# A change to a kernel

A Trainium2 kernel in raw Bass. Each change is traced through the code before it is run; then its result is given, and at the end why.

## The inputs

From the reference program:

~~~python
D_MODEL = 1024
BATCH = 1
SEQ = 256
DEPTH = 1
MEM_LEN = 256
EPS = 1e-6
DA_HEADS = 4
DA_QK_DIM = 64
DA_V_DIM = 2 * DA_QK_DIM
DA_WIDTH = DA_HEADS * DA_V_DIM
QK_WIDTH = DA_HEADS * 2 * DA_QK_DIM
POOL_WINDOWS = (2, 4, 8, 16)
POOL_GROUPS = len(POOL_WINDOWS)
POOL_WIDTH = D_MODEL - DA_WIDTH
POOL_GROUP_DIM = POOL_WIDTH // POOL_GROUPS
MIX_WIDTH = DA_WIDTH + POOL_WIDTH
IN_WIDTH = 2 * QK_WIDTH + DA_WIDTH + POOL_WIDTH
ROPE_THETA = 500000.0
ROPE_DIM = DA_QK_DIM // 4
BLOCK_Q = 128
X_HEADS = 4
X_HEAD_DIM = D_MODEL // X_HEADS
D_FF = -(-(8 * D_MODEL) // (3 * 256)) * 256
DEPTH_2 = 2
RET_HEADS = 4
RET_DK = 128
RET_DV = 128
RET_CHUNK = 128
ROPE_BASE = 10000.0
NSA_HEADS = 8
NSA_KV_GROUPS = 2
NSA_HPG = NSA_HEADS // NSA_KV_GROUPS
NSA_HD = 64
CMP_BLOCK = 32
CMP_STRIDE = 16
SLC_BLOCK = 64
N_SELECT = 8
FORCED_LOCAL = 2
FORCE_BONUS = 1.0e4
WINDOW = 512
Q_BLOCK = 128
HGRN_HEADS = 8
HGRN_DK = D_MODEL // HGRN_HEADS
HGRN_DV = D_MODEL // HGRN_HEADS
HGRN_CHUNK = 64
def setup_inputs(seed=0):
    out = dict(first_inputs(seed))
    for name, value in second_inputs(seed + 1).items():
        if name != "x":
            out[name + "_2"] = value
    return out
def setup_inputs(seed=0):
    import zlib
    import numpy as np
    out = dict(_drawn_inputs(seed))
    spreads = {}
    factors = {'lambda_k1': 2.851,
     'lambda_q2': 3.004,
     'g_subln': 4.361,
     'g_mix_post': 3.166,
     'g_x_pre': 3.662,
     'g_x_post': 11.748,
     'g_ffn_pre': 9.649,
     'g_ffn_post': 20.283,
     'cmp_pos_k_2': 33.501,
     'cmp_w1_k_2': 3.064,
     'cmp_w2_k_2': 2.983,
     'cmp_pos_v_2': 18.45,
     'hgrn_norm_g_2': 67.453,
     'norm_mix_g_2': 2.974,
     'norm_ffn_g_2': 7.033}
    for name, (base, spread) in spreads.items():
        noise = np.random.default_rng([zlib.crc32(name.encode()), seed]).standard_normal(out[name].shape)
        drawn = base * np.exp(spread * noise) if base else spread * noise
        out[name] = __import__('jax').numpy.asarray(drawn.astype(out[name].dtype))
    for name, factor in factors.items():
        out[name] = (out[name] * factor).astype(out[name].dtype)
    return out
~~~

## The kernel

This version passes the check below. Parts that the changes do not touch are left out, as marked.

~~~python
import math
from contextlib import ExitStack
import numpy as np
import concourse.bass as bass
from concourse import mybir
ALU = mybir.AluOpType
ACT = mybir.ActivationFunctionType
AX = mybir.AxisListType.X
F32 = mybir.dt.float32
F32R = mybir.dt.float32r
I32 = mybir.dt.int32
P = 128
D = 1024
S = 256
NT = S // P
KT = D // P
# ... lines 17 to 21 left out
UNIT = 2048
RING = 4
# ... lines 24 to 33 left out
BASE = {}
N_UNITS = 0
for _name, _n in PHASES:
    BASE[_name] = N_UNITS
# ... lines 38 to 43 left out
PAIRS = {"out": (2, 3, 0, 1), "xo": (0, 1, 2, 3), "eo": (2, 3, 0, 1), "oo": (0, 1, 2, 3)}
# ... lines 45 to 54 left out
POW_COL = {}
_at = 0
for _name in POWS:
    POW_COL[_name] = slice(_at, _at + POW_N.get(_name, 1))
    _at += POW_N.get(_name, 1)
N_POW = _at
# ... lines 61 to 68 left out
GAIN = {}
# ... lines 70 to 85 left out
def build(nc, stream, x_in, mem_in, pos_in, gains_in, rows_in, consts_in, poolm_in, wpool_in, retm_in,
# ... lines 87 to 89 left out
    def sem(name):
        if name not in sems:
            sems[name] = ctx.enter_context(nc.semaphore(name))
        return sems[name]
    def sb(stack, name, shape, dt=F32):
        return stack.enter_context(nc.sbuf_tensor("s_" + name, shape, dt))
    with ctx:
        raw = sb(ctx, "raw", [P, RING, UNIT])
        whi = sb(ctx, "whi", [P, RING, UNIT], F32R)
        wlo = sb(ctx, "wlo", [P, RING, UNIT], F32R)
        xn = sb(ctx, "xn", [P, NT, D])
        y = sb(ctx, "y", [P, NT, D])
        sb(ctx, "x2_pad", [P, 16])
        x2 = sb(ctx, "x2", [P, KT, 2 * S], F32R)
        xTh, xTl = x2[:, :, 0:S], x2[:, :, S:2 * S]
        cst = sb(ctx, "cst", [P, N_CONST])
        gains = sb(ctx, "gains", [P, N_GAIN])
        gb = sb(ctx, "gb", [P, D])
        ms = sb(ctx, "ms", [P, N_POW])
        rstd = sb(ctx, "rstd", [P, N_POW])
# ... lines 110 to 112 left out
        rb = sb(ctx, "rb", [P, S])
# ... lines 114 to 118 left out
        def gain(name, k=0):
            a, _ = GAIN[name]
# ... lines 121 to 152 left out
        sg = sb(f_, "sg", [P, 2, 512])
        hb = sb(f_, "hb", [P, 2, 512])
# ... lines 155 to 160 left out
        nqT = sb(b_, "nqT", [P, 4, S])
# ... lines 162 to 191 left out
        c_ = ExitStack()
        qd = sb(c_, "qd", [P, 8, S])
        kd = sb(c_, "kd", [P, 8, S])
        fT = sb(c_, "fT", [P, 8 * S])
        tot = sb(c_, "tot", [P, 8 * S // 2 + 8 * S // 4])
        vh = sb(c_, "vh", [P, NT, D])
        gh = sb(c_, "gh", [P, NT, D])
# ... lines 199 to 205 stand in the diff
        c_.close()
        GT = ctx.enter_context(nc.psum_tensor("GT", [P, 4, 512], F32))
        DD = ctx.enter_context(nc.psum_tensor("D", [P, 4, 512], F32))
        G, TB = [GT[:, i, :] for i in range(2)], [GT[:, 2 + i, :] for i in range(2)]
        DB = [DD[:, i, :] for i in range(4)]
        hi_ready, lo_ready, unit_done = sem("hi_ready"), sem("lo_ready"), sem("unit_done")
        landed = [sem(f"raw_landed{i}") for i in range(RING)]
        bank_read = [sem("bank_read0"), sem("bank_read1")]
        ms_ready, rstd_ready = sem("ms_ready"), sem("rstd_ready")
        NORMS = [("g_mix_pre", "x0", None), ("g_mem", "mem", None), ("g_x_pre", "x1", 1),
                 ("g_ffn_pre", "x2", 2), ("mix0", "e0", 3), ("ffn0", "f0", 4), ("mix1", "o0", 5),
                 ("ffn1", "f1", 6)]
        def halves(ap):
            return ap.rearrange("p (a b) -> p a b", a=2)
        def same_rows(ap, n):
            return ap.rearrange("p (a b) -> p a b", a=1).broadcast_to([ap.shape[0], n, ap.shape[-1]])
# ... lines 222 to 225 left out
        def bank(u):
            base = max(b for b in BASE.values() if b <= u)
            return (u - base) % 2
        def pow_at(name):
            return POWS.index(name)
# ... lines 231 to 233 left out
        def norm_banks(n):
            if n == 2:
                return [DB[2], DB[3], TB[0], TB[1]]
            ph = {3: "xo", 4: "dn0", 5: "eo", 6: "dn1", 7: "oo"}.get(n)
# ... lines 238 to 240 left out
        def wait_sum(eng, ph, c):
            if c < 3:
                eng.wait_ge(sem("sum_done"), 3 * list(SUMS).index(ph) + c + 1)
            else:
                eng.wait_ge(unit_done, sum_at(ph, N_OF[ph] - 1) + 1)
# ... lines 246 to 252 left out
        def chunk(t_, c):
            return t_[:, c // 2, 512 * (c % 2):512 * (c % 2) + 512]
        block = ctx.enter_context(nc.Block())
        @block.sync
        def _(sp):
            for t in range(NT):
                sp.dma_start(xn[:, t, :], x_in[t * P:(t + 1) * P, :]).then_inc(sem(f"x_in{t}"), 16)
            for i in range(4):
                sp.dma_start(raw[:, 0, 512 * i:512 * i + 512], stream[0, :, 512 * i:512 * i + 512])\
                    .then_inc(sem(f"first_in{i}"), 16)
            for j in range(1, RING):
                sp.dma_start(raw[:, j, :], stream[j, :, :]).then_inc(landed[j], 16)
                if j == 1:
                    sp.dma_start(cst[:, CONST_FIRST:], consts_in[:, CONST_FIRST:]).then_inc(sem("cst_in"), 16)
            with sp.Fori(1, N_UNITS // RING) as i:
                for j in range(RING):
                    sp.wait_ge(lo_ready, i * RING + (j - RING + 1))
                    sp.dma_start(raw[:, j, :], stream[bass.ds(i * RING + j, 1), :, :]
                                 .rearrange("a p n -> p (a n)")).then_inc(landed[j], 16)
# ... lines 272 to 279 stand in the diff
        @block.gpsimd
        def _(pool):
            pool.wait_ge(sem("cst_first_in"), 16)
            def power(name):
                c, n = POW_COL[name], POW_N.get(name, 1)
                pool.wait_ge(ms_ready, pow_at(name) + 1)
                nc.gpsimd.tensor_tensor(rstd[:, c], ms[:, c], const("half")[:, 0:n],
                                        ALU.pow).then_inc(rstd_ready, 1)
            def load_row(r, version):
                pool.wait_ge(sem("x_part"), 4 * version)
                pool.dma_start(gb[:], rows_in[r, :].partition_broadcast(P)).then_inc(sem("gb_in"), 16)
# ... lines 291 to 300 left out
            pool.dma_start(gb[:], rows_in[0, :].partition_broadcast(P)).then_inc(sem("gb_in"), 16)
# ... lines 302 to 331 left out
            pool.wait_ge(sem("x_part"), 4 * 5)
# ... lines 333 to 341 left out
        def _(act):
            def split(u, i=None):
# ... lines 344 to 347 left out
                if u >= RING:
                    act.wait_ge(unit_done, k * RING + (u - RING + 1))
# ... lines 350 to 352 left out
            def norm_squares(n, src, scratch, version=None, parts=range(4)):
                for c in parts:
                    if version is not None:
                        act.wait_ge(sem("x_part"), 4 * (version - 1) + c + 1)
                    if n == 0 and c % 2 == 0:
                        act.wait_ge(sem(f"x_in{c // 2}"), 16)
                    nc.scalar.activation(scratch(c), chunk(src, c), ACT.Square, scale=D ** -0.5,
                                         accum_out=ss[:, 16 + c:17 + c]).then_inc(sem("norm_sq"), 1)
            def norm_hi(n, dst, kts=range(KT)):
                for kt in kts:
                    if kt % 2 == 0:
                        act.wait_ge(sem("norm_tr"), 4 * n + kt // 2 + 1)
                    nc.scalar.activation(dst[:, kt, :], halves(norm_banks(n)[kt // 2][:])[:, kt % 2, :], ACT.Copy,
                                         scale=gain(NORMS[n][0], kt)).then_inc(sem("norm_hi"), 1)
            def rb_copy(n):
                act.wait_ge(sem("rb_spread"), n - 2)
                nc.scalar.activation(rb[:], DB[3][:, 0:S], ACT.Copy).then_inc(sem("rb_ready"), 1)
# ... lines 370 to 376 left out
            def evac_rows(u, dst, col, func=ACT.Copy):
                act.wait_ge(unit_done, u + 1)
                for t in range(NT):
                    ins = nc.scalar.activation(dst[:, t, :], halves(G[bank(u)][:])[:, t, :], func,
                                               scale=col[:, t:t + 1])
                ins.then_inc(bank_read[bank(u)], 1)
            def evac(u, dst, func=ACT.Copy, scale=1.0):
                act.wait_ge(unit_done, u + 1)
                nc.scalar.activation(dst, halves(G[bank(u)][:]), func, scale=scale)\
                    .then_inc(bank_read[bank(u)], 1)
            def rope_raw(j, u, buf, which):
                act.wait_ge(unit_done, u + 1)
# ... lines 389 to 395 left out
            def post_squares(ph):
                for c in range(4):
                    wait_sum(act, ph, c)
                    scale = D ** -0.5
                    if ph == "dn0":
                        act.wait_ge(sem("up_scale"), 1)
                        scale = up_scale[:, c // 2:c // 2 + 1]
# ... lines 403 to 407 left out
            def mlp(f):
                u0, p0 = BASE[f"gu{f}"], f * (GU // 2)
                def pair(q, i=None):
                    k = 0 if i is None else i
                    act.wait_ge(sem("gate_sum"), k * 2 + (p0 + q + 1))
                    nc.scalar.activation(sg[:, q % 2, :], sg[:, q % 2, :], ACT.Silu).then_inc(sem("silu_made"), 1)
# ... lines 414 to 416 left out
                    dst = hTh[:, 2 * q:2 * q + 2, :] if i is None else hTh[:, bass.ds(i * 4 + 2 * q, 2), :]
# ... lines 418 to 438 left out
            def evac_scaled(u, dst):
                act.wait_ge(unit_done, u + 1)
                act.wait_ge(rstd_ready, pow_at("x0.1") + 1)
                for t in range(NT):
                    ins = nc.scalar.activation(dst[:, t, :], halves(G[bank(u)][:])[:, t, :], ACT.Copy,
                                               scale=rstd[:, POW_COL[f"x0.{t}"]])
                ins.then_inc(bank_read[bank(u)], 1)
# ... lines 446 to 469 left out
            for g in range(4):
                if g % 2 == 0:
                    act.wait_ge(sem("pool_mix"), g // 2 + 1)
                nc.scalar.activation(xTh[:, 4 + g, :], halves(DB[2 + g // 2][:])[:, g % 2, :], ACT.Copy,
                                     scale=gain("pool_scale", g)).then_inc(sem("pool_hi"), 1)
# ... lines 475 to 477 left out
            def exps(s):
                kend = P * (s % 2 + 1)
                act.wait_ge(sem("da_max"), s + 1)
                for m in range(2):
                    ins = nc.scalar.activation(sm[:, s % 2, m, 0:kend], sm[:, s % 2, m, 0:kend], ACT.Exp,
                                               bias=small[:, 8 + 2 * (s % 2) + m:9 + 2 * (s % 2) + m],
                                               scale=0.125,
# ... lines 485 to 517 left out
            for hp in range(2):
                act.wait_ge(sem("da_T"), hp + 1)
                nc.scalar.activation(xTh[:, 2 * hp:2 * hp + 2, :], halves(DB[hp][:]), ACT.Copy,
                                     scale=small[:, 20:21]).then_inc(sem("da_hi"), 1)
# ... lines 522 to 533 left out
            def x_exp(h):
                act.wait_ge(sem("x_max"), h + 1)
                for t in range(NT):
                    ins = nc.scalar.activation(px[:, h % 2, t, :], halves(DB[h % 2][:])[:, t, :], ACT.Exp,
                                               bias=small[:, 24 + 2 * (h % 2) + t:25 + 2 * (h % 2) + t],
                                               scale=xq_scale[:, t:t + 1],
# ... lines 540 to 581 left out
            act.wait_ge(bank_read[bank(u0 + 2)], bank_reads(u0 + 3)[bank(u0 + 2)])
# ... lines 583 to 588 left out
            act.wait_ge(bank_read[bank(u0 + 3)], bank_reads(u0 + 4)[bank(u0 + 3)])
# ... lines 590 to 595 left out
            act.wait_ge(unit_done, u0 + 6)
# ... lines 597 to 599 left out
            for t in range(NT):
                nc.scalar.activation(vsw[:, t, :], G[t][:, 0:256], ACT.Copy, scale=e0[:, t:t + 1])\
                    .then_inc(bank_read[bank(u0 + 4 + t)], 1)
# ... lines 603 to 641 left out
            nc.scalar.activation(pc[:], pc[:], ACT.Exp, scale=0.125).then_inc(sem("cmp_exp"), 1)
# ... lines 643 to 671 left out
                                     on[:].rearrange("p (t b two) n -> p b t two n", t=NT, two=2)[:, hp],
                                     ACT.Square).then_inc(sem("gn_sq"), 1)
            split(u0 + 13 + RING)
# ... lines 675 to 681 stand in the diff
            mlp(1)
            norm(6, BASE["dn1"] + DN - 1, 3)
            u0 = BASE["od"]
            o0 = rstd[:, POW_COL["o0.0"].start:POW_COL["o0.1"].stop]
            for j in range(8):
# ... lines 687 to 690 left out
                if j % 4 < 2:
                    nc.scalar.activation(qd[:, 2 * k:2 * k + 2, :], qd[:, 2 * k:2 * k + 2, :], ACT.Silu)\
# ... lines 693 to 703 left out
            def hg_hi(b):
                act.wait_ge(sem("hg_T"), b + 1)
                dst = ah if b < 2 else xTh
                nc.scalar.activation(dst[:, 2 * b:2 * b + 2, :], halves(DB[b][:]), ACT.Copy,
                                     scale=gain("hgrn")).then_inc(sem("hg_hi"), 1)
# ... lines 709 to 726 left out
            split(u0 + 15 + RING)
            hg_hi(2)
            hg_hi(3)
# ... lines 730 to 736 stand in the diff
            def link(ins):
                chain[0] += 1
                ins.then_inc(sem("dve_chain"), 1)
                dve.wait_ge(sem("dve_chain"), chain[0])
            def split(u, i=None):
                if u >= N_UNITS:
                    return
                k = 0 if i is None else i
                dve.wait_ge(hi_ready, k * RING + (u + 1))
                n = KT * NG_COLS if u == NG_UNIT else UNIT
                nc.vector.tensor_tensor(wlo[:, u % RING, 0:n], raw[:, u % RING, 0:n],
                                        whi[:, u % RING, 0:n], ALU.subtract).then_inc(lo_ready, 1)
# ... lines 749 to 755 left out
            def norm_mean(n, name, t):
                dve.wait_ge(sem("norm_sq"), 4 * n + 2 * t + 2 if n else 4)
                tile_mean(name, t, 16)
            def mem_scaled(t):
                dve.wait_ge(rstd_ready, pow_at(f"mem.{t}") + 1)
                nc.vector.tensor_scalar(y[:, t, :], y[:, t, :], rstd[:, POW_COL[f"mem.{t}"]], None, ALU.mult)\
                    .then_inc(sem("mem_scaled"), 1)
            def norm_lo(n, dst_h, dst_l, kts=range(KT)):
                for kt in kts:
                    if kt % 2 == 0:
                        dve.wait_ge(sem("norm_hi"), KT * n + kt + 2)
                    nc.vector.scalar_tensor_tensor(
                        dst_l[:, kt, :], halves(norm_banks(n)[kt // 2][:])[:, kt % 2, :], gain(NORMS[n][0], kt),
                        dst_h[:, kt, :], ALU.mult, ALU.subtract).then_inc(sem("xT_ready"), 1)
            def scaled_rstd(dst, name, factor):
                dve.wait_ge(rstd_ready, pow_at(name + ".1") + 1)
                return nc.vector.tensor_scalar(dst, rstd[:, POW_COL[name + ".0"].start:POW_COL[name + ".1"].stop],
                                               factor, None, ALU.mult)
            def norm_rest(n, last, between=None):
                name = NORMS[n][1]
                norm_lo(n, xTh, xTl)
                norm_mean(n, name, 0)
                norm_mean(n, name, 1)
                split(last - 1 + RING)
# ... lines 780 to 790 stand in the diff
                sin = sinT if which == "_a" else rsin
                link(nc.vector.tensor_tensor(halves(buf[:, j % 2, :]), halves(buf[:, j % 2, :]),
                                             same_rows(sin[:], 2), ALU.mult))
                nc.vector.tensor_tensor(dst, dst, halves(buf[:, j % 2, :]), ALU.add)\
                    .then_inc(sem("rope_done" + which), 1)
            def rope_cos(j, u, dst, which):
                dve.wait_ge(sem("rope_raw" + which), j + 1)
                cos = cosT if which == "_a" else rcos
                nc.vector.tensor_tensor(dst, halves(G[bank(u)][:]), same_rows(cos[:], 2), ALU.mult)\
                    .then_inc(bank_read[bank(u)], 1)
            def post_norm(k0, ph, name):
                o = sum_banks(ph)
                g = [gb[:, 512 * (c % 2):512 * (c % 2) + 512] for c in range(4)]
                def gained(c):
                    dve.wait_ge(sem("post_sq"), 4 * k0 + c + 1)
                    if ph == "dn0":
                        ins = nc.vector.scalar_tensor_tensor(chunk(y, c), o[c][:], rstd[:, POW_COL[f"x2.{c // 2}"]],
                                                             g[c], ALU.mult, ALU.mult)
                    else:
                        ins = nc.vector.tensor_tensor(chunk(y, c), o[c][:], g[c], ALU.mult)
                    if c % 2:
                        link(ins)
                def update(c):
                    k = POW_COL[f"{name}.{c // 2}"]
                    dve.wait_ge(rstd_ready, pow_at(f"{name}.{c // 2}") + 1)
                    nc.vector.scalar_tensor_tensor(chunk(xn, c), chunk(y, c), rstd[:, k], chunk(xn, c),
                                                   ALU.mult, ALU.add).then_inc(sem("x_part"), 1)
                dve.wait_ge(sem("gb_in"), 16 * (k0 + 1))
                gained(0)
                dve.wait_ge(sem("post_sq"), 4 * k0 + 2)
                tile_mean(name, 0, 24)
                gained(1)
                update(0)
                gained(2)
                update(1)
                dve.wait_ge(sem("post_sq"), 4 * k0 + 4)
                tile_mean(name, 1, 24)
# ... lines 828 to 834 stand in the diff
                        ins = nc.vector.tensor_tensor(chunk(xn, c), sum_banks(ph)[c][:], chunk(xn, c), ALU.add)
                    else:
                        ins = nc.vector.scalar_tensor_tensor(chunk(xn, c), sum_banks(ph)[c][:],
# ... lines 838 to 844 stand in the diff
                    split(BASE[ph] + j + RING)
            def mlp(f):
                u0, p0 = BASE[f"gu{f}"], f * (GU // 2)
                def both_halves(dst, b):
                    return nc.vector.reduce_sum(halves(dst), b.rearrange("p f (a s) -> p f s a", a=2), AX)
                def pair(q, i=None):
                    k = 0 if i is None else i
                    gate, up = gate_up_banks(q)
                    dve.wait_ge(unit_done, k * 4 + (u0 + 2 * q + 1))
                    both_halves(sg[:, q % 2, :], gate).then_inc(sem("gate_read"), 1)
                    if i is None and q == 0:
# ... lines 856 to 860 left out
                    dve.wait_ge(unit_done, k * 4 + (u0 + 2 * q + 2))
                    if i is not None or p0 + q >= 2:
                        dve.wait_ge(sem("h_hi"), k * 2 + (p0 + q - 1))
                    both_halves(hb[:, q % 2, :], up).then_inc(sem("up_sum"), 1)
# ... lines 865 to 871 left out
                    nc.vector.tensor_tensor(hTl[:, at_, :], halves(hb[:, q % 2, :]), hTh[:, at_, :],
                                            ALU.subtract).then_inc(sem("h_lo"), 1)
# ... lines 874 to 881 left out
            nc.vector.memset(gb[:, 0:512], 0.0).then_inc(sem("warm_in"), 1)
# ... lines 883 to 944 left out
            for j in range(4):
# ... lines 946 to 948 left out
                if j == 3:
                    for g in range(4):
                        if g % 2 == 0:
                            dve.wait_ge(sem("pool_hi"), g + 2)
                        nc.vector.scalar_tensor_tensor(xTl[:, 4 + g, :], halves(DB[2 + g // 2][:])[:, g % 2, :],
                                                       gain("pool_scale", g), xTh[:, 4 + g, :], ALU.mult,
                                                       ALU.subtract).then_inc(sem("pool_lo"), 1)
# ... lines 956 to 1015 left out
            dve.wait_ge(rstd_ready, pow_at("subln") + 1)
# ... lines 1017 to 1019 left out
            for hp in range(2):
                dve.wait_ge(sem("da_hi"), hp + 1)
                nc.vector.scalar_tensor_tensor(xTl[:, 2 * hp:2 * hp + 2, :], halves(DB[hp][:]),
                                               small[:, 20:21], xTh[:, 2 * hp:2 * hp + 2, :], ALU.mult,
                                               ALU.subtract).then_inc(sem("da_lo"), 1)
# ... lines 1025 to 1049 left out
            def x_lo(h):
                dve.wait_ge(sem("x_hi"), h + 1)
                nc.vector.tensor_tensor(xTl[:, 2 * h:2 * h + 2, :], halves(DB[2 + h % 2][:]),
                                        xTh[:, 2 * h:2 * h + 2, :], ALU.subtract).then_inc(sem("x_lo"), 1)
# ... lines 1054 to 1071 left out
            norm_rest(3, BASE["xo"] + 3)
            scaled_rstd(up_scale, "x2", D ** -0.5).then_inc(sem("up_scale"), 1)
            mlp(0)
            post_norm(2, "dn0", "p_ffn")
# ... lines 1076 to 1082 stand in the diff
            evac_scaled(u0 + 2, halves(braw[:, 0, :]))
            split(u0 + 1 + RING)
            evac_scaled(u0 + 3, halves(braw[:, 1, :]))
            dve.wait_ge(sem("kc_out"), 1)
            dve.wait_ge(sem("cmps_in"), 16)
            for half in range(2):
                r = slice(64 * half, 64 * half + 64)
# ... lines 1090 to 1101 left out
            nc.vector.tensor_tensor(rcos[:], rcos[:], rb[:], ALU.mult).then_inc(sem("ret_tables"), 1)
            nc.vector.tensor_tensor(rsin[:], rsin[:], rb[:], ALU.mult).then_inc(sem("ret_tables"), 1)
# ... lines 1104 to 1143 left out
            def n_lo(hp):
                dve.wait_ge(sem("n_hi"), hp + 1)
                nc.vector.tensor_tensor(nl[:, hp, :], n_out_bank(hp), nh[:, hp, :],
                                        ALU.subtract).then_inc(sem("n_lo"), 1)
# ... lines 1148 to 1233 left out
            def ret_scaled(hp):
                dve.wait_ge(rstd_ready, pow_at(f"gn{hp}") + 1)
                nc.vector.tensor_tensor(by_pair[:, hp], by_pair[:, hp], spread(rstd[:, POW_COL[f"gn{hp}"]]),
# ... lines 1237 to 1244 stand in the diff
            n_lo(3)
            ret_copy(0)
            ret_decay(2)
# ... lines 1248 to 1260 left out
            ret_lo(0)
            ret_lo(1)
            split(BASE["eo"] + RING)
            split(BASE["eo"] + 1 + RING)
            add_sum("eo")
            norm_rest(5, BASE["eo"] + 3)
            mlp(1)
            add_sum("dn1", "f0")
# ... lines 1269 to 1275 stand in the diff
            norm_rest(6, BASE["dn1"] + DN - 1, first_hg)
            scaled_rstd(vh_scale, "o0", DK_HG ** -0.5).then_inc(sem("vh_scale"), 1)
            t_of = {1: fT[:], 2: tot[:, 0:1024], 4: tot[:, 1024:1536], 8: tot[:, 0:256],
                    16: tot[:, 1024:1152], 32: tot[:, 0:64], 64: tot[:, 1024:1056]}
            def merge(idx, hg):
                dve.wait_ge(sem(f"hg_prod{hg}"), idx + 1)
                q4, k4 = qd[:, 4 * hg:4 * hg + 4, :], kd[:, 4 * hg:4 * hg + 4, :]
                if idx == 0:
                    nc.vector.tensor_tensor(q4, q4, fT[:, 1024 * hg:1024 * hg + 1024]
# ... lines 1285 to 1301 left out
            def keep(idx, hg):
                half, g4 = P // 2, slice(4 * hg, 4 * hg + 4)
# ... lines 1304 to 1312 left out
                else:
                    blocks = at[:, g4, :, :].rearrange("p h t n -> p (h t) n")
                    for part in range(2):
                        k = slice(half * part, half * part + half)
                        dst, mask = blocks[k, :, k], same_rows(hgm[k, idx, k], 2 * 4)
                        src = DB[2 * hg + idx % 2][k, :]
                        if idx == 0:
                            src = src.rearrange("p (a n) -> p a n", a=8)
                        else:
                            s = LEVELS[idx - 1]
                            dst = dst.rearrange("p a (b two s) -> p a b two s", two=2, s=s)[:, :, :, 1, :]
                            mask = mask.rearrange("p a (b two s) -> p a b two s", two=2, s=s)[:, :, :, 1, :]
                            src = src[:, 0:256].rearrange("p (a b s) -> p a b s", a=8, s=s)
                        ins = nc.vector.copy_predicated(dst, mask, src)
                ins.then_inc(sem(f"hg_kept{hg}"), 1)
            def hg_lo(b):
                dve.wait_ge(sem("hg_hi"), b + 1)
                dst, high = (al, ah) if b < 2 else (xTl, xTh)
# ... lines 1331 to 1346 left out
            def hg_scaled(half):
                k = POW_COL[f"hg{half}"]
                dve.wait_ge(rstd_ready, pow_at(f"hg{half}") + 1)
                dve.wait_ge(sem("hg_gated"), 2 * half + 2)
# ... lines 1351 to 1390 left out
            hg_lo(3)
            sum_splits("oo")
            add_sum("oo")
# ... lines 1394 to 1408 stand in the diff
                (sh, sl), (mh, ml) = stat, mov
                nc.tensor.matmul(out_, sh, mh, start=start, stop=False)
                nc.tensor.matmul(out_, sh, ml, start=False, stop=False)
                return nc.tensor.matmul(out_, sl, mh, start=False, stop=stop)
            def wait_unit(u, i=None):
                k = 0 if i is None else i
                pe.wait_ge(lo_ready, k * RING + (u + 1))
            def wait_bank(u):
                n = bank_reads(u)[bank(u)]
                if n > 0:
                    pe.wait_ge(bank_read[bank(u)], n)
            def columns(u, act_h, act_l, ready=None):
                hi = whi[:, u % RING, :].rearrange("p (k n) -> p k n", k=KT)
                lo = wlo[:, u % RING, :].rearrange("p (k n) -> p k n", k=KT)
                for f in range(2):
                    for kt in range(KT):
                        if ready is not None and f == 0:
                            pe.wait_ge(ready[0], ready[1] + max(kt + 1, 2))
# ... lines 1427 to 1430 left out
            def wide_columns(u, o):
                hi = whi[:, u % RING, :].rearrange("p (k n) -> p k n", k=KT)
                lo = wlo[:, u % RING, :].rearrange("p (k n) -> p k n", k=KT)
# ... lines 1434 to 1445 left out
            def values_and_gates(u):
                n, c = 256 + NG_COLS, UNIT * (u % RING)
                hi, lo = (w[:].rearrange("p r n -> p (r n)")[:, c:c + KT * n].rearrange("p (k n) -> p k n", n=n)
# ... lines 1449 to 1456 left out
                ins.then_inc(unit_done, 2)
            def rows(u, act_h, act_l, ready=None, o=None, between=None):
                hi = whi[:, u % RING, :].rearrange("p (k n) -> p k n", k=KT)
                lo = wlo[:, u % RING, :].rearrange("p (k n) -> p k n", k=KT)
                for t in range(NT):
                    if between is not None and t == 1:
                        between()
                    for kt in range(KT):
                        if ready is not None and t == 0:
                            pe.wait_ge(ready[0], ready[1] + kt + 1)
# ... lines 1467 to 1470 left out
            def unit(u, kind, act_h=None, act_l=None, **kw):
# ... lines 1472 to 1475 left out
                kind(u, act_h, act_l, **kw).then_inc(unit_done, 1)
            def late_kv(j, between=None):
                wait_unit(LATE_UNIT[j])
                rows(LATE_UNIT[j], memTh, memTl, o=late_kv_bank(j), between=between).then_inc(unit_done, 1)
# ... lines 1480 to 1491 left out
            def first_unit():
                hi, lo = (w[:, 0, :].rearrange("p (k n) -> p k n", k=KT) for w in (whi, wlo))
# ... lines 1494 to 1496 left out
                for i in range(5):
                    if i < 4:
                        pe.wait_ge(sem("norm_hi"), 2 * i + 2)
# ... lines 1500 to 1506 left out
                    if i >= 1:
                        pe.wait_ge(sem("xT_ready"), 2 * i)
# ... lines 1509 to 1516 left out
                ins.then_inc(unit_done, 1)
            def second_unit(u):
                hi, lo = (w[:, u % RING, :].rearrange("p (k n) -> p k n", k=KT) for w in (whi, wlo))
# ... lines 1520 to 1533 left out
                ins.then_inc(unit_done, 1)
# ... lines 1535 to 1543 left out
            def chunk_transposes(n, c):
                o, t = norm_banks(n), c // 2
                pe.wait_ge(sem("x_part"), 4 * (NORMS[n][2] - 1) + c + 1)
                for kt in range(4 * (c % 2), 4 * (c % 2) + 4):
                    col = S * (kt % 2) + P * t
# ... lines 1549 to 1579 stand in the diff
                for kt in range(KT):
                    pe.wait_ge(sem("xT_ready"), KT * n + max(kt + 1, 2))
                    for f in range(2):
                        c = slice(P * f, P * f + P)
                        ins = passes(G[bank(u)][:, S * f:S * f + S], (hi[:, kt, c], lo[:, kt, c]),
                                     (xTh[:, kt, :], xTl[:, kt, :]), kt == f == 0, kt == KT - 1 and f == 1)
                ins.then_inc(unit_done, 1)
            def rb_spread(n):
                name = NORMS[n][1]
                pe.wait_ge(rstd_ready, pow_at(name + ".1") + 1)
# ... lines 1590 to 1593 left out
            def sum_unit(ph, j, act_h=None, act_l=None, first=None, late=False, n=None, between={}, scores=None):
                act_h = xTh if act_h is None else act_h
                act_l = xTl if act_l is None else act_l
                u, last = sum_at(ph, j), N_OF[ph] - 1
                wait_unit(u)
                hi = whi[:, u % RING, :].rearrange("p (k n) -> p k n", k=2)
                lo = wlo[:, u % RING, :].rearrange("p (k n) -> p k n", k=2)
                if first is None:
                    first = 2 * (PAIRS[ph][j] if ph in PAIRS else j)
                for b, o in enumerate(sum_banks(ph)):
                    c, w = slice(P * (b // 2), P * (b // 2) + P), slice(512 * (b % 2), 512 * (b % 2) + 512)
                    if n is not None and b == 3:
                        chunk_transposes(n, 0)
                    if b in between:
                        between[b]()
                    if scores is not None and b >= 2:
                        pe.wait_ge(sem(scores), b + 1)
                    if late and SUMS[ph][b][0] == "G":
# ... lines 1612 to 1617 stand in the diff
                        ins.then_inc(sem("sum_done"), 1)
                ins.then_inc(unit_done, 1)
            def mlp(f):
                u0, p0, n = BASE[f"gu{f}"], f * (GU // 2), [3, 5, 7][f]
                def pair(q, i=None):
                    k = 0 if i is None else i
                    for c, read in ((0, "gate_read"), (1, "up_sum")):
                        u = u0 + 2 * q + c
                        if i is None and q == 0 and c == 0:
# ... lines 1627 to 1634 left out
                        wide_columns(u, gate_up_banks(q)[c]).then_inc(unit_done, 1)
# ... lines 1636 to 1655 left out
            pe.wait_ge(rstd_ready, pow_at("x0.1") + 1)
# ... lines 1657 to 1681 left out
            pe.wait_ge(sem("xT_ready"), 16)
# ... lines 1683 to 1737 left out
            def head_transposes(src, waits, signal, pairs, first=0):
                pe.wait_ge(*waits)
                for hp in range(first, first + pairs):
                    for h in (2 * hp, 2 * hp + 1):
                        for t in range(NT):
                            ins = nc.tensor.transpose(DB[hp][:, S * (h % 2) + P * t:S * (h % 2) + P * t + P],
                                                      src(t, h), ident)
                    ins.then_inc(signal, 1)
            sum_unit("out", 1)
            pe.wait_ge(sem("da_nat"), 7)
            late_kv(5, lambda: head_transposes(lambda t, h: un[:, t, P * h:P * h + P], (sem("da_normed"), 1),
                                               sem("da_T"), 2))
            for j in range(2):
# ... lines 1751 to 1757 stand in the diff
                n = bank_reads(u0 + h + 1)
                pe.wait_ge(bank_read[bank(u0 + h)], n[bank(u0 + h)])
                if h == 0:
                    pe.wait_ge(sem("xT_ready"), 24)
# ... lines 1762 to 1779 left out
            def x_out(h):
# ... lines 1781 to 1783 left out
                for dt in range(2):
                    c = S * h + P * dt
                    for mt in range(2):
# ... lines 1787 to 1793 stand in the diff
            x_scores(1)
            x_transposes(0)
            unit(u0 + 3, columns)
# ... lines 1797 to 1803 left out
            sum_unit("xo", 0, scores="x_exp")
            x_transposes(3)
            x_out(2)
            x_out(3)
# ... lines 1808 to 1816 stand in the diff
                    pe.wait_ge(sem("ret_probs"), h - 1)
                nc.tensor.matmul(DB[h % 2][:, 0:256], rkT[:, h, 0:P], rqT[:, h, :], start=True, stop=True)
                nc.tensor.matmul(DB[h % 2][:, 256:384], rkT[:, h, P:S], rqT[:, h, P:S], start=True, stop=True)\
                    .then_inc(sem("ret_scores"), 1)
            def ret_out(h):
# ... lines 1822 to 1824 left out
                c = slice(P * h, P * h + P)
# ... lines 1826 to 1880 left out
            def n_out(p):
# ... lines 1882 to 1886 left out
                o, half = n_out_bank(p), (slice(0, 64), slice(64, 128))
# ... lines 1888 to 1937 left out
            pe.wait_ge(bank_read[bank(u0 + 11)], bank_reads(u0 + 12)[bank(u0 + 11)])
# ... lines 1939 to 1942 left out
            for b in range(2):
                pe.wait_ge(bank_read[b], bank_reads(BASE["eo"])[b])
            pe.wait_ge(sem("n_lo"), 4)
            sum_unit("eo", 0, nh, nl, 0)
            sum_unit("eo", 1, nh, nl, 2, between={2: lambda: head_transposes(
# ... lines 1948 to 1957 stand in the diff
            def level(idx, hg):
                if idx == 0 and hg == 0:
                    pe.wait_ge(sem("xT_ready"), 56)
# ... lines 1961 to 1966 left out
                half = P // 2
# ... lines 1968 to 1990 left out
            def hg_out(half):
                pe.wait_ge(sem(f"hg_kept{half}"), 9)
# ... lines 1993 to 2006 left out
            def hg_transposes(half):
                head_transposes(lambda t, h: oh[:, half, t, h % 4, :], (sem("hg_normed"), 2 * half + 2), sem("hg_T"),
# ... lines 2009 to 2028 left out
            sum_unit("oo", 0, ah, al, 0, between={1: lambda: level(8, 1), 2: lambda: hg_out(1)})
            pe.wait_ge(sem("hg_lo"), 2)
            sum_unit("oo", 1, ah, al, 2, between={2: lambda: hg_transposes(1)})
# ... lines 2032 to 2038 stand in the diff
    cf = np.zeros((P, N_CONST), np.float32)
    def put(name, a):
        at, n = CONST[name]
# ... lines 2042 to 2151 left out
~~~

## The check

Each version is built for the chip and then run in the instruction-level simulator with its race detector on. The run must end, and the outputs must be finite and agree with the reference within bounds. A version can fail by a data race, a semaphore race, a deadlock, NaN or inf, wrong values, a read of memory that it has not written, or a refusal by the build. The simulator fills memory that was never written with NaN and refuses most reads of bytes that still belong to an earlier tile.

## Change 1, to the kernel above

~~~diff
--- before.py
+++ after.py
@@ -199,7 +199,7 @@
         hgm = sb(c_, "hgm", [P, 8, P], I32)
         at = sb(c_, "at", [P, 8, NT, P])
         at_off = sb(c_, "at_off", [P, 8, P])
-        sb(c_, "ah_pad", [P, 8])
+        sb(c_, "ah_pad", [P, 56])
         ah = sb(c_, "ah", [P, 4, S], F32R)
         al = sb(c_, "al", [P, 4, S], F32R)
         oh = qd[:].rearrange("p (g t a) (b n) -> p g t (a b) n", g=2, t=NT, n=P)
@@ -272,8 +272,8 @@
             for u in range(N_UNITS // RING * RING, N_UNITS):
                 sp.wait_ge(lo_ready, u - RING + 1)
                 sp.dma_start(raw[:, u % RING, :], stream[u, :, :]).then_inc(landed[u % RING], 16)
-            for c in range(4):
-                sp.wait_ge(sem("out_ready"), c + 1)
+            for c, ready in ((0, "out_scaled"), (1, "out_scaled"), (3, "last_scaled")):
+                sp.wait_ge(sem(ready), c + 1 if c < 3 else 1)
                 sp.dma_start(out[c // 2 * P:c // 2 * P + P, 512 * (c % 2):512 * (c % 2) + 512], chunk(y, c))\
                     .then_inc(sem("stored"), 16)
             sp.wait_ge(sem("stored"), 16 * 4)
@@ -675,7 +675,7 @@
             split(BASE["eo"] + RING)
             for hp in range(2):
                 act.wait_ge(sem("ret_T"), hp + 1)
-                nc.scalar.activation(xTh[:, 2 * hp:2 * hp + 2, :], halves(DB[hp][:]), ACT.Copy)\
+                nc.scalar.activation(xTh[:, 4 + 2 * hp:6 + 2 * hp, :], halves(DB[hp][:]), ACT.Copy)\
                     .then_inc(sem("ret_hi"), 1)
             split(BASE["eo"] + 1 + RING)
             norm(5, BASE["eo"] + 3, 3)
@@ -730,7 +730,14 @@
             sum_splits("oo")
             norm(7, BASE["oo"] + 3, 3)
             mlp(2)
-            norm_squares(8, xn, lambda c: chunk(y, c), 7)
+            norm_squares(8, xn, lambda c: (sg, hb)[c // 2][:, c % 2, :], 7)
+            for c in range(3):
+                act.wait_ge(sem("out_gained"), c + 1)
+                act.wait_ge(rstd_ready, pow_at(f"fin.{c // 2}") + 1)
+                nc.scalar.activation(chunk(y, c), chunk(y, c), ACT.Copy, scale=rstd[:, POW_COL[f"fin.{c // 2}"]])\
+                    .then_inc(sem("out_scaled"), 1)
+            act.wait_ge(sem("out_scaled"), 3)
+            act.dma_start(out[P:2 * P, 0:512], chunk(y, 2)).then_inc(sem("stored"), 16)
         @block.vector
         def _(dve):
             chain = [0]
@@ -780,11 +787,10 @@
                 if between is not None:
                     between()
                 split(last + RING)
-            def evac_scaled(u, dst):
-                r, n, _ = dst.shape
+            def evac_scaled(u, dst, src=None):
                 dve.wait_ge(unit_done, u + 1)
-                nc.vector.tensor_tensor(dst, G[bank(u)][0:r, 0:S * n].rearrange("p (a n) -> p a n", n=S),
-                                        same_rows(rb[0:r, :], n), ALU.mult)\
+                nc.vector.tensor_tensor(dst, halves((G[bank(u)] if src is None else src)[:]), same_rows(rb[:], 2),
+                                        ALU.mult)\
                     .then_inc(bank_read[bank(u)], 1)
             def rope_turn(j, dst, buf, which):
                 dve.wait_ge(sem("rope_raw" + which), j + 1)
@@ -828,7 +834,7 @@
                 gained(3)
                 update(2)
                 update(3)
-            def add_sum(ph, late=None):
+            def add_sum(ph, late=None, gained=None):
                 for c in range(4):
                     wait_sum(dve, ph, c)
                     if late is None:
@@ -838,7 +844,9 @@
                                                              rstd[:, POW_COL[f"{late}.{c // 2}"]], chunk(xn, c),
                                                              ALU.mult, ALU.add)
                     ins.then_inc(sem("x_part"), 1)
-                    if ph == "dn2" and c == 1:
+                    if gained is not None and c == 1:
+                        dve.wait_ge(sem("x_part"), 4 * 6 + 1)
+                        gained(0)
                         norm_mean(8, "fin", 0)
             def sum_splits(ph):
                 for j in range(N_OF[ph] - 2):
@@ -1076,7 +1084,7 @@
             u0 = BASE["ev"]
             def first_queries():
                 dve.wait_ge(sem("rb_ready"), 2)
-                evac_scaled(u0, nqT[:, 0:2, :])
+                evac_scaled(u0, nqT[:, 0:2, :], DB[0])
             norm_rest(4, BASE["dn0"] + DN - 1, first_queries)
             evac_scaled(u0 + 1, nqT[:, 2:4, :])
             split(u0 + RING)
@@ -1237,8 +1245,8 @@
                                         ALU.mult).then_inc(sem("ret_normed"), 1)
             def ret_lo(hp):
                 dve.wait_ge(sem("ret_hi"), hp + 1)
-                nc.vector.tensor_tensor(xTl[:, 2 * hp:2 * hp + 2, :], halves(DB[hp][:]),
-                                        xTh[:, 2 * hp:2 * hp + 2, :], ALU.subtract).then_inc(sem("ret_lo"), 1)
+                nc.vector.tensor_tensor(xTl[:, 4 + 2 * hp:6 + 2 * hp, :], halves(DB[hp][:]),
+                                        xTh[:, 4 + 2 * hp:6 + 2 * hp, :], ALU.subtract).then_inc(sem("ret_lo"), 1)
             dve.wait_ge(sem("retd_in"), 16)
             ret_decay(0)
             ret_decay(1)
@@ -1269,7 +1277,8 @@
             u0 = BASE["od"]
             def hg_scaled_in(j):
                 k = 2 * (j // 4) + j % 2
-                evac_scaled(u0 + j, qd[:, 2 * k:2 * k + 2, :] if j % 4 < 2 else halves(fT[:, 512 * k:512 * k + 512]))
+                evac_scaled(u0 + j, qd[:, 2 * k:2 * k + 2, :] if j % 4 < 2 else halves(fT[:, 512 * k:512 * k + 512]),
+                            DB[0] if j == 0 else None)
             def first_hg():
                 dve.wait_ge(sem("rb_ready"), 4)
                 hg_scaled_in(0)
@@ -1394,15 +1403,18 @@
             norm_rest(7, BASE["oo"] + 3)
             mlp(2)
             dve.wait_ge(sem("gb_in"), 64)
-            add_sum("dn2", "f1")
-            for c in range(4):
-                if c == 1:
-                    norm_mean(8, "fin", 1)
-                k = POW_COL[f"fin.{c // 2}"]
-                dve.wait_ge(rstd_ready, pow_at(f"fin.{c // 2}") + 1)
-                nc.vector.scalar_tensor_tensor(chunk(y, c), chunk(xn, c), rstd[:, k],
-                                               gb[:, 512 * (c % 2):512 * (c % 2) + 512], ALU.mult, ALU.mult)\
-                    .then_inc(sem("out_ready"), 1)
+            def out_gained(c):
+                nc.vector.tensor_tensor(chunk(y, c), chunk(xn, c), gb[:, 512 * (c % 2):512 * (c % 2) + 512], ALU.mult)\
+                    .then_inc(sem("out_gained"), 1)
+            add_sum("dn2", "f1", out_gained)
+            out_gained(1)
+            norm_mean(8, "fin", 1)
+            out_gained(2)
+            out_gained(3)
+            dve.wait_ge(rstd_ready, pow_at("fin.1") + 1)
+            dve.wait_ge(sem("out_gained"), 4)
+            nc.vector.tensor_scalar(chunk(y, 3), chunk(y, 3), rstd[:, POW_COL["fin.1"]], None, ALU.mult)\
+                .then_inc(sem("last_scaled"), 1)
         @block.tensor
         def _(pe):
             def passes(out_, stat, mov, start, stop):
@@ -1549,31 +1561,59 @@
                     ins = nc.tensor.transpose(o[kt // 2][:, col:col + P], xn[:, t, P * kt:P * kt + P], ident)
                     if t == NT - 1 and kt % 2:
                         ins.then_inc(sem("norm_tr"), 1)
-            def norm_transposes(n):
+            def block_low(u, o, n, kt, first):
+                lo = wlo[:, u % RING, :].rearrange("p (k n) -> p k n", k=KT)
+                pe.wait_ge(sem("norm_hi"), KT * n + kt + 1)
+                for f in range(2):
+                    nc.tensor.matmul(o(f), lo[:, kt, P * f:P * f + P], xTh[:, kt, :], start=kt == 0 and f <= first,
+                                     stop=False)
+            def boundary(n, u, o, first):
                 if n < 5:
                     chunk_transposes(n, 0)
-                if 3 <= n <= 4:
                     keep_clock(norm_banks(n)[3], 2)
-                for c in (2, 1, 3):
-                    chunk_transposes(n, c)
+                    chunk_transposes(n, 2)
+                chunk_transposes(n, 1)
+                wait_unit(u)
+                block_low(u, o, n, 0, first)
+                block_low(u, o, n, 1, first)
+                chunk_transposes(n, 3)
+                block_low(u, o, n, 2, first)
+                block_low(u, o, n, 3, first)
             def first_wide(u, o, n):
-                hi, lo = (w[:, u % RING, :].rearrange("p (k n) -> p k n", k=KT) for w in (whi, wlo))
-                wait_unit(u)
+                def low(f):
+                    return o[:, f, 0:S]
+                hi = whi[:, u % RING, :].rearrange("p (k n) -> p k n", k=KT)
+                boundary(n, u, low, 1)
                 for kt in range(KT):
-                    pe.wait_ge(sem("norm_hi"), KT * n + kt + 1)
+                    pe.wait_ge(sem("xT_ready"), KT * n + kt + 1)
+                    if kt >= 4:
+                        block_low(u, low, n, kt, 1)
                     for f in range(2):
                         c = slice(P * f, P * f + P)
                         if kt == 0:
-                            pe.wait_ge(sem("xT_ready"), KT * n + 1)
-                            nc.tensor.matmul(o[:, f, :], hi[:, kt, c], x2[:, kt, :], start=True, stop=False)
-                        nc.tensor.matmul(o[:, f, 0:S], lo[:, kt, c], xTh[:, kt, :], start=False, stop=False)
-                    if kt >= 1:
-                        pe.wait_ge(sem("xT_ready"), KT * n + kt + 1)
-                        for f in range(2):
-                            ins = nc.tensor.matmul(o[:, f, :], hi[:, kt, P * f:P * f + P], x2[:, kt, :], start=False,
+                            nc.tensor.matmul(o[:, f, 0:S], hi[:, kt, c], xTh[:, kt, :], start=False, stop=False)
+                            nc.tensor.matmul(o[:, f, S:2 * S], hi[:, kt, c], xTl[:, kt, :], start=False, stop=False)
+                        else:
+                            ins = nc.tensor.matmul(o[:, f, :], hi[:, kt, c], x2[:, kt, :], start=False,
                                                    stop=kt == KT - 1)
                 ins.then_inc(unit_done, 1)
             def first_columns(u, n):
+                def half(f):
+                    return DB[0][:, S * f:S * f + S]
+                hi = whi[:, u % RING, :].rearrange("p (k n) -> p k n", k=KT)
+                boundary(n, u, half, 0)
+                for kt in range(KT):
+                    pe.wait_ge(sem("xT_ready"), KT * n + kt + 1)
+                    if kt >= 4:
+                        block_low(u, half, n, kt, 0)
+                    for f in range(2):
+                        c = slice(P * f, P * f + P)
+                        nc.tensor.matmul(half(f), hi[:, kt, c], xTh[:, kt, :], start=False, stop=False)
+                        ins = nc.tensor.matmul(half(f), hi[:, kt, c], xTl[:, kt, :], start=False,
+                                               stop=kt == KT - 1 and f == 1)
+                ins.then_inc(unit_done, 1)
+            def first_queries():
+                u, n = BASE["xq"], 2
                 hi, lo = (w[:, u % RING, :].rearrange("p (k n) -> p k n", k=KT) for w in (whi, wlo))
                 wait_unit(u)
                 wait_bank(u)
@@ -1612,6 +1652,8 @@
                         k = int(SUMS[ph][b][1])
                         pe.wait_ge(bank_read[k], bank_reads(BASE[ph])[k])
                     for kk in range(2):
+                        if n is not None and b == 3 and kk == 1:
+                            chunk_transposes(n, 2)
                         ins = passes(o[:], (act_h[:, first + kk, c], act_l[:, first + kk, c]),
                                      (hi[:, kk, w], lo[:, kk, w]), j == 0 and kk == 0, j == last and kk == 1)
                     if j == last and b < 3:
@@ -1751,7 +1793,8 @@
                 pe.wait_ge(sem("da_lo"), j + 1)
                 sum_unit("out", 2 + j)
             late_kv(6)
-            norm_transposes(2)
+            for c in (0, 2, 1, 3):
+                chunk_transposes(2, c)
             late_kv(7)
             u0 = BASE["xq"]
             def x_scores(h):
@@ -1787,7 +1830,7 @@
                         ins = nc.tensor.matmul(halves(DB[2 + h % 2][:])[:, dt, :], vx[:, mt, c:c + P],
                                                pxT[:, h % 2, mt, :], start=(mt == 0), stop=(mt == 1))
                 ins.then_inc(sem("x_out"), 1)
-            first_columns(u0, 2)
+            first_queries()
             unit(u0 + 1, columns)
             x_scores(0)
             unit(u0 + 2, columns)
@@ -1808,9 +1851,7 @@
             for j in range(1, 4):
                 pe.wait_ge(sem("x_lo"), j + 1)
                 sum_unit("xo", j)
-            norm_transposes(3)
             mlp(0)
-            norm_transposes(4)
             u0 = BASE["ev"]
             def ret_scores(h):
                 if h >= 2:
@@ -1948,10 +1989,8 @@
                 lambda t, h: on[:, 4 * t + h, :], (sem("ret_normed"), 2), sem("ret_T"), 2)})
             for j in range(2):
                 pe.wait_ge(sem("ret_lo"), j + 1)
-                sum_unit("eo", 2 + j, n=5 if j else None)
-            norm_transposes(5)
+                sum_unit("eo", 2 + j, first=4 + 2 * j, n=5 if j else None)
             mlp(1)
-            norm_transposes(6)
             u0 = BASE["od"]
             first_columns(u0, 6)
             rb_spread(6)
@@ -2032,7 +2071,6 @@
             for j in range(2, 4):
                 pe.wait_ge(sem("hg_lo"), j + 1)
                 sum_unit("oo", j, n=7 if j == 3 else None)
-            norm_transposes(7)
             mlp(2)
 def _constants():
     p = np.arange(P)
~~~

### Trace

1. Hunks in order.
- `ah_pad`: 8 to 56 fp32, +192 bytes per partition.
- SP: stores y chunks 0, 1, 3 on `out_scaled`/`last_scaled`.
- ACT: `ret_hi` writes xTh slots 4..7. Norm 8 scratch becomes `sg`/`hb`. ACT scales y chunks 0..2 and stores chunk 2.
- DVE: `evac_scaled` gains `src` and is fixed at two halves. `add_sum` gains `gained`. DB[0] is the source for the first ev and od units. `ret_lo` uses slots 4..7. The final norm is rewritten.
- PE: `norm_transposes` is removed. `block_low`, `boundary` and new `first_wide`, `first_columns`, `first_queries` appear. Chunk 2 is transposed inside `sum_unit` at b == 3, kk == 1. eo uses `first=4 + 2 * j`.

2. Are all four chunks transposed once per norm, in a legal order? Norm 2 does (0, 2, 1, 3) explicitly. Norms 3 and 4 do 0, 2, 1, 3 in `boundary`. Norms 5 and 7 get 0 and 2 in `sum_unit`, then 1 and 3. Norm 6 gets `n` from a dn1 call that is left out; the removed `norm_transposes` also skipped chunk 0 for n >= 5, so a call with n=6 must exist there. `norm_tr` rises only for t == 1 and odd kt: twice at chunk 2, twice at chunk 3. ACT's `4 * n + kt // 2 + 1` meets them in that order.

3. Can PE stall inside `sum_unit`? Chunk 2 of norm 5 waits `x_part` >= 4*4+3 = 19. DVE's `add_sum` c=2 waits `sum_done` for bank 2, incremented at the end of b == 2, before this wait. It does not need `unit_done`; only c=3 does. DVE's splits before `add_sum("eo")` need ACT splits on units eo+4 and eo+5, which wait for PE's units eo and eo+1, already done. No cycle.

4. Does early `norm_hi` overwrite an operand still being read? After chunk 2, ACT may write xTh 0..3 while bank 3, kk=1 remains. eo j=3 has first = 6, so kk=1 reads slot 7. oo uses PAIRS (0,1,2,3): j=3 gives first = 6, slot 7 again. dn1's printed users work on `hTh`/`hTl`. `norm_lo` writes xTl 0..3 only after `add_sum`, whose c=3 waits for the last sum unit's `unit_done`. Slots 4..7 wait for chunk 3, issued after the sum; matmuls complete in program order, so its increment implies those reads ended.

5. ret data: hp=0 goes to 4..5, hp=1 to 6..7, in both ACT and DVE. `sum_unit("eo", 2 + j, first=4 + 2 * j)` reads 4..5 and 6..7. The old first was 2*PAIRS = 0 and 2, so head order against weights is unchanged. Old xTh readers (ev units) precede the `ret_T` transposes on PE.

6. `boundary` waits: could `wait_unit(u)` before chunk 3 hang? For norm 5, u = eo+4, supplied by `split(BASE["eo"] + RING)`, ahead of `add_sum("eo")`. The dn and oo cases come from `sum_splits`, j=0. `block_low` 0 and 1 need `norm_hi` 8n+1 and 8n+2, which need only `norm_tr` 4n+1. Blocks 2 and 3 need 4n+2. Chunk 2 provides both. The body of ACT's `norm` is left out; its printed squares need x_part, not chunk 3's transposes.

7. Accumulation bits, `first_wide`: at kt=0 f=0 and f=1 both start, each in its own bank, columns 0:256. Bits for 256:512 are clear. The hi pass at kt=0 adds on 0:256 and overwrites on 256:512 with xTl. From kt=1 the 512-wide matmul adds everywhere. Low blocks 0..3 come from `boundary`, 4..7 from the loop: each once.

8. `first_columns`: only f=0, kt=0 starts, clearing bank DB[0]. f=1 overwrites its clear columns. Then hi*xTh and hi*xTl accumulate for all eight kt. Three products, each once. Intervening transposes target norm banks, and a clear reaches only its own bank.

9. Is DB[0] free, and not a norm bank, for n = 4 and 6? `SUMS`, the tail of `norm_banks` and `gate_up_banks` are left out. The old code wrote G[0] only after `xT_ready` reached KT*n + 2, fitting G[0] being the first norm bank there. That is suggestive only; the printed lines neither show nor exclude DB[0] as a sum or norm bank. Earlier gate reads feed the hidden values that dn consumes.

10. One later writer of DB[0], `ret_scores(0)`, depends on rqT/rkT from DVE ropes issued after `evac_scaled(u0, ..., DB[0])`. Another, `level(0, 0)`, depends on qd, filled by that evacuation and then passed through Silu. `rb_spread` feeds DB[3]. Reader and writer name the same bank: `half(f)` on DB[0], `halves(DB[0][:])` on DVE. The increment on `bank_read[bank(u)]` still occurs, so `bank_reads` totals hold. The dropped `wait_bank(u)` guarded G only.

11. `evac_scaled` shapes: nqT[:, 0:2, :], qd pairs, halves of 512 columns: all [128, 2, 256]. No printed caller has another shape. Callers in omitted lines cannot be checked.

12. Early writing of gate banks in norms 5 and 7: PE now writes after `x_part` +3 rather than +4. DVE may then be reading sum bank 3. The gate bank had to differ from the norm banks before as well. ret and hg readers of DB are closed by `ret_lo` and `hg_lo` waits.

13. Final norm, DVE: x_part stands at 24. c=0 gives 25, c=1 gives 26. `wait_ge(x_part, 25)` orders xn chunk 0 before `gained(0)`. `norm_mean(8, "fin", 0)` waits norm_sq 34; ACT's square of chunk 1 waited x_part 26, so chunk 1's write is complete before `out_gained(1)`. norm_sq 36 carries 27 and 28 for chunks 2 and 3. Same-engine reads are thus semaphore-ordered, which the Trainium skill's VectorE page says the DRAIN alone does not give.

14. Scaling: `out_gained` 1, 2, 3 match chunks 0, 1, 2. ACT waits fin.0, then fin.1. DVE waits fin.1 and `out_gained` 4 before scaling chunk 3 in place. ACT finishes its squares before scaling; those need x_part 28, and DVE needs nothing from the scaling. No cycle.

15. Scratch: sg and hb are [P,2,512]; c=0,1 use sg, c=2,3 use hb. DVE's last hb read (`h_lo`) precedes the dn2 sums and x_part 25. y is no longer scratch there, so gained y is not overwritten.

16. Stores: SP waits out_scaled 1 and 2, last_scaled 1. ACT waits out_scaled 3, then writes out[P:2P, 0:512], which is chunk 2. SP's tuple with c=3 writes columns 512:1024 of tile 1. Four DMAs give 64, and only the full 64 is awaited, so sharing `stored` is unambiguous.

17. Space: +192 bytes; the total cannot be formed.

18. Ranking: no printed line shows a failure. The riskiest access is PE's early write of DB[0] in `first_columns`. Its reuse by `ret_scores(0)` is closed by DVE order through `evac_scaled(u0, nqT[:, 0:2, :], DB[0])` before the ropes, while its freedom at entry rests on omitted bank tables. The forecast is a pass, with a PSUM bank race as the main alternative.

Verdict before the run: it passes the check (chance of passing: 76 in 100).

### Result

The version passed the check. It also gave the right result on a Trainium2 chip.

## Why change 1 passed

A near version failed with a data race:

~~~text
RaceCondition: Single-core race (core 0)
WRITE(s_x2) without proper synchronization with prior op READ(s_x2) which is PE instruction #3269, but this WRITE is only synchronized with PE instructions through #3267.
Prior Instruction I-6246 :  PE Matmult out=[dt.float32@D_set+1536:[[2048, 128], [1, 512]]] in=[dt.float32r@s_wlo_set+5632:[[8192, 128], [1, 512]], dt.float32r@s_x2_set+1664:[[4096, 128], [1, 128]]] start_tensor_calc=False stop_tensor_calc=False tile_size=(128, 128) tile_position=(0, 0) 
[cut]
~~~

From that version to this one:

~~~diff
--- before.py
+++ after.py
@@ -676,5 +676,5 @@
             for hp in range(2):
                 act.wait_ge(sem("ret_T"), hp + 1)
-                nc.scalar.activation(xTh[:, 2 * hp:2 * hp + 2, :], halves(DB[hp][:]), ACT.Copy)\
+                nc.scalar.activation(xTh[:, 4 + 2 * hp:6 + 2 * hp, :], halves(DB[hp][:]), ACT.Copy)\
                     .then_inc(sem("ret_hi"), 1)
             split(BASE["eo"] + 1 + RING)
@@ -1246,6 +1246,6 @@
             def ret_lo(hp):
                 dve.wait_ge(sem("ret_hi"), hp + 1)
-                nc.vector.tensor_tensor(xTl[:, 2 * hp:2 * hp + 2, :], halves(DB[hp][:]),
-                                        xTh[:, 2 * hp:2 * hp + 2, :], ALU.subtract).then_inc(sem("ret_lo"), 1)
+                nc.vector.tensor_tensor(xTl[:, 4 + 2 * hp:6 + 2 * hp, :], halves(DB[hp][:]),
+                                        xTh[:, 4 + 2 * hp:6 + 2 * hp, :], ALU.subtract).then_inc(sem("ret_lo"), 1)
             dve.wait_ge(sem("retd_in"), 16)
             ret_decay(0)
@@ -1990,5 +1990,5 @@
             for j in range(2):
                 pe.wait_ge(sem("ret_lo"), j + 1)
-                sum_unit("eo", 2 + j, n=5 if j else None)
+                sum_unit("eo", 2 + j, first=4 + 2 * j, n=5 if j else None)
             mlp(1)
             u0 = BASE["od"]
~~~

The place where it could most easily have broken is the chunk-2 transposition now issued inside the last `sum_unit`, at `b == 3 and kk == 1`. Chunk 2 raises `norm_tr` twice, which lets ACT's `norm_hi` write xTh slots 0 to 3 while three matmuls of bank 3 are still to run.

The near version used the default `first = 2 * (PAIRS[ph][j] ...)`, 2*1 = 2 for "eo", j = 3, so kk = 1 read slot 3. The message fits: `s_x2_set+1664` = 3*512 + 128 is slot 3, columns 128 on. `s_wlo_set+5632` = 2*2048 + 1024 + 512 is kk = 1 and the upper 512 columns. Output `D_set+1536` is `DB[3]`. This is the second matmul of `passes`. The order reached only #3267, likely the last chunk-2 transpose, two before #3269. The message does not name the writer; likely it is `norm_hi` on slot 3.

Here `first=4 + 2 * j` gives 6, so kk = 1 reads slot 7, and the two `ret_hi`/`ret_lo` hunks fill slots 4 to 7. Slots 4 to 7 are rewritten only after chunk 3, which `boundary` issues after the sum. The deciding rule is in code and message: a signal covers only PE work up to the instruction carrying it.

The trace in hindsight. The forecast was right. Step 4 decided it, with step 5: it asked whether early `norm_hi` overwrites an operand still being read, and closed it with slot 7 for both "eo" and "oo".

Step 3 has a false number. `NORMS[5]` carries version 4, so chunk 2 of norm 5 waits for `x_part` >= 4*3 + 3 = 15, not 19; `add_sum("eo")` raises `x_part` from 12 to 16, so 19 could not be met there. The step's finding of no cycle holds with 15.

Step 6 has a false detail: "The dn and oo cases come from `sum_splits`, j=0". `split(BASE[ph] + j + RING)` at j = 0 gives unit 4 of the phase. That is the next phase's first unit for "oo". A dn phase of D_FF = 2816 rows at 256 per unit has 11 units, so its next unit would need j = 7.

Steps 2, 6, 9, 10 and 11 leaned on left-out calls, bank tables or bodies. The simulator's pass settles the doubt about `DB[0]` at entry for its race detector; the correct chip run agrees but proves no ordering.

To carry over. When a transposition that signals another engine is moved inside an accumulation, list the operand slots the remaining matmuls read and check that the released writer touches none of them before a later signal.
